# A change to a kernel

A Trainium2 kernel in raw Bass. Each change is traced through the code before it is run; then its result is given, and at the end why.

## The inputs

From the reference program:

~~~python
D_MODEL = 1024
BATCH = 1
SEQ = 1024
DEPTH = 1
GRID_W = 64
CTX_LEN = 256
N_FOURIER_GROUPS = 4
FOURIER_GROUP_W = 128
FOURIER_W = N_FOURIER_GROUPS * FOURIER_GROUP_W
N_HEADS = 8
QK_NOPE = 64
QK_ROPE = 32
HEAD_QK = QK_NOPE + QK_ROPE
V_DIM = 64
Q_LORA = 256
KV_LORA = 128
MLA_W = N_HEADS * V_DIM
N_BRANCH = 2
D_FF = 4 * D_MODEL
D_IN = FOURIER_W + Q_LORA + KV_LORA + QK_ROPE + N_BRANCH * D_MODEL
ROPE_THETA = 10000.0
Q_BLOCK = 128
EPS = 1e-6
DEPTH_2 = 2
N_MEM = 256
D_MAIN = D_MODEL
N_POOL_GROUPS = 4
POOL_WINDOWS = (2, 4, 8, 16)
POOL_GROUP = D_MAIN // N_POOL_GROUPS
FOX_HEADS = 16
FOX_HEAD_DIM = D_MAIN // FOX_HEADS
MEM_HEADS = 4
MEM_HEAD_DIM = 128
D_MEM = MEM_HEADS * MEM_HEAD_DIM
D_MIX = D_MAIN + D_MEM
D_IN_2 = 2 * D_MIX
N_A = DEPTH_2 // 2
N_B = DEPTH_2 - N_A
ALPHA = (2 * DEPTH_2) ** 0.25
BETA = (8 * DEPTH_2) ** -0.25
LN_EPS = 1e-5
_drawn_inputs = setup_inputs
def setup_inputs(seed=0):
    out = dict(first_inputs(seed))
    for name, value in second_inputs(seed + 1).items():
        if name != "x":
            out[name + "_2"] = value
    return out
def setup_inputs(seed=0):
    import zlib
    import numpy as np
    out = dict(_drawn_inputs(seed))
    spreads = {}
    factors = {'ctx': 8.0,
     'c_ctx': 6.529,
     'norm1_g': 7.826,
     'b_gate': 8.0,
     'q_norm_g': 8.0,
     'w_qb': 3.868,
     'kv_norm_g': 8.0,
     'q_gain': 8.0,
     'k_gain': 8.0,
     'mem_2': 3.037,
     'w_mem_kv_2': 2.868,
     'pool_scale_2': 3.3}
    for name, (base, spread) in spreads.items():
        noise = np.random.default_rng([zlib.crc32(name.encode()), seed]).standard_normal(out[name].shape)
        drawn = base * np.exp(spread * noise) if base else spread * noise
        out[name] = __import__('jax').numpy.asarray(drawn.astype(out[name].dtype))
    for name, factor in factors.items():
        out[name] = (out[name] * factor).astype(out[name].dtype)
    return out
~~~

## The kernel

This version passes the check below. Parts that the changes do not touch are left out, as marked.

~~~python
import math
from contextlib import ExitStack
import concourse.bass as bass
import numpy as np
from concourse import mybir
ALU = mybir.AluOpType
ACT = mybir.ActivationFunctionType
AXX = mybir.AxisListType.X
F = mybir.dt.float32
R = mybir.dt.float32r
P = 128
T = 1024
CTX = 256
KEYS = T + CTX
D = 1024
KT = D // P
HALF = 512
PW = 1024
NH, NOPE, ROPE, VD = 8, 64, 32, 64
# ... lines 20 to 24 left out
FOX = 16
MH = 4
MIX = D + MH * P
MT = MIX // P
# ... lines 29 to 32 left out
COLS = {}
# ... lines 34 to 41 left out
P0 = {}
_n = 0
for _name, _w in PANELS:
    P0[_name] = _n
# ... lines 46 to 107 left out
FILL = (4, 4, 4, 3, 2, 1, 2, 1, 2, 1)
FILL_LAST = (3, 3, 3, 3, 2, 2, 0, 0, 0, 0)
# ... lines 110 to 133 left out
def build(nc, d, out, upto=99, dbg=None):
    ctx = ExitStack()
    with ctx:
# ... lines 137 to 155 left out
        rs = sb("rs", [P, KEYS])
# ... lines 157 to 161 left out
        krate, krows = small("krate", 40, [P, NH, 10]), small("krows", 120, [P, P])
        acc = sb("acc", [P, KEYS])
# ... lines 164 to 194 left out
        kvhi, kvlo = at("kvhi", 138, [P, KEYS], R), at("kvlo", 143, [P, KEYS], R)
# ... lines 196 to 199 left out
        krs = [at("kr_hi", 64, [P, KEYS], R), at("kr_lo", 69, [P, KEYS], R)]
        stg = [[at(f"stg{j}{n}", (64, 74)[j] + 4 * n, [P, T], R) for n in range(2)] for j in range(2)]
        vst = [at(f"vst{j}", (64, 74)[j], [P, NH, 2, P], R) for j in range(2)]
# ... lines 203 to 211 left out
        Ea = [[at(f"Ea{j}{n}", 64 + 20 * j + 10 * n, [P, 10, CTX], R) for n in range(2)] for j in range(2)]
        Va = [at(f"Va{j}", 104 + 5 * j, [P, 10, P], R) for j in range(2)]
        keyB = [(acc[:, 0:T], acc[:, T:KEYS]), (rs[:, 0:T], at("keyB1", 158, [P, CTX])[:, :])]
        qrate = at("qrate", 159, [P, KT, NH])
        o32 = [at(f"o32{j}", 114 + 4 * j, [P, T]) for j in range(2)]
        At = [at("At_hi", 0, [P, NG, T], R), at("At_lo", 16, [P, NG, T], R)]
        sg = [[rs[:, 0:T], acc[:, 0:T]], [at(f"sg{j}", 64 + 4 * j, [P, T])[:, :] for j in range(2)]]
# ... lines 219 to 224 left out
        pu = [rs[:, 0:T + 16], acc[:, 0:T + 16]]
# ... lines 226 to 228 left out
        Y32 = at("Y32", 48, [P, MT, T])
        Qm = [[at(f"Qm{j}{n}", 24 + 8 * j + 4 * n, [P, T], R) for n in range(2)] for j in range(2)]
        Km = [[at(f"Km{j}{n}", 44 - 4 * j + n, [P, CTX], R) for n in range(2)] for j in range(2)]
# ... lines 232 to 237 left out
        SGm = rs[:, 0:T]
        maskc = tmp[1][:, KEYS - P:KEYS]
# ... lines 240 to 243 left out
        ncB = at("ncB", 32, [P, T])
        ET = [[at("ETa_hi", 36, [P, 6, CTX], R), at("ETa_lo", 42, [P, 6, CTX], R)],
# ... lines 246 to 251 stand in the diff
        dsq = at("dsq", 128, [P, T])
        mean, var, mean2 = stat[:, 0:8], stat_pool[:, 0:8], stat_pool[:, 8:16]
        ln_eps = stat[:, 13:14]
        Yb = [at("Yb_hi", 0, [P, MT, T], R), at("Yb_lo", 48, [P, MT, T], R)]
        ps = ctx.enter_context(nc.psum_tensor("ps", [P, 8 * HALF], F))
        G = [ps[:, 0:1024], ps[:, 1024:2048]]
        def scratch(name, *shape):
            return nc.dram_tensor(name, shape, F, kind="Internal").ap()
        mk_d = scratch("mk_d", 2, 2, P, MH, CTX)
        mv_d = scratch("mv_d", 2, 2, P, 2, HALF)
        gate_d = scratch("gate_d", 16, P, T)
        qn_d, qr_d = scratch("qn_d", 2, 4, P, T), scratch("qr_d", 2, 2, P, T)
        kn_d, kr_d = scratch("kn_d", 2, 4, P, KEYS), scratch("kr_d", 2, ROPE, KEYS)
# ... lines 265 to 270 stand in the diff
        def S(name):
            if name not in sems:
                sems[name] = ctx.enter_context(nc.semaphore(name))
            return sems[name]
# ... lines 275 to 278 left out
        def evicted(eng, stage, tiles, i, t):
            if isinstance(i, int):
                t, i = t + tiles * i, 0
            n = T0[stage] + t
            eng.wait_ge(g_free[n % 2], n // 2 + 1 + (tiles // 2) * i + PRIMED["g_free"])
        def pair_of(stage, t):
            n = T0[stage] + t
            return G[n % 2], g_free[n % 2]
        def panels_done(eng, stage, per, i, j):
            eng.wait_ge(S("panel_done"), P0[stage] + per * i + j + 1)
        def pair(pe, stage, tiles, i, t):
            if isinstance(i, int):
                t, i = t + tiles * i, 0
            n = T0[stage] + t
# ... lines 293 to 312 left out
        SLOTS = 8 * NH
# ... lines 314 to 318 left out
        def on(stage):
            return ORDER.index(stage) <= upto
        def sp_program(sp):
            def load_panel(stage, per, i, j):
# ... lines 323 to 326 left out
                sp.wait_ge(S("split"), q - 1)
# ... lines 328 to 338 left out
            def placed(buf, q):
# ... lines 340 to 346 left out
                p0 = P0["gates"]
# ... lines 348 to 407 left out
            for q in range(2, LEAD):
                sp.wait_ge(S("split"), q - 1)
# ... lines 410 to 419 left out
            if on("gates"):
# ... lines 421 to 435 left out
                def store_prep(n):
# ... lines 437 to 443 left out
                    for m in range(2):
                        if kind == "kctx":
                            sp.dma_start(kn_d[m].rearrange("i p c -> p i c")[:, :, T:KEYS], f32(stg[j][m][:, :]).rearrange("p (i c) -> p i c", c=CTX)).then_inc(done, 16)
# ... lines 447 to 462 left out
                for t in range(16):
# ... lines 464 to 481 left out
                    if t == 10:
# ... lines 483 to 485 left out
                        sp.dma_start(Draw[:, 65:P], d["w"][DFT_AT + 9][:, 1:64]).then_inc(S("rope_loaded"), 16)
                        sp.dma_start(Draw[:, P:P + 2], d["w"][DFT_AT + 10][:, 0:2]).then_inc(S("rope_loaded"), 16)
                    if t == 13:
                        sp.wait_ge(S("rates"), 9)
                        sp.dma_start(rate_d.rearrange("h (t p) -> (h t) p", p=P), krows[0:NH * 10, :]).then_inc(S("rate_stored"), 16)
            if on("mla"):
                def head_qk(h):
                    a, b = (64 * (h % 2), 64 * (h % 2) + 64), (32 * (h % 4), 32 * (h % 4) + 32)
                    for n in range(2):
# ... lines 495 to 499 left out
                def head_rates(h):
                    for b, c in zip(keyB[h % 2], (slice(0, T), slice(T, KEYS))):
                        sp.dma_start(b, rate_d[h:h + 1, c].to_broadcast([P, c.stop - c.start])).then_inc(S(f"ml_qk{h % 2}"), 16)
                def head_v(h):
                    sp.dma_start(f32(Va[h % 2][:, :, :]), v_d[:, h]).then_inc(S(f"head_v{h % 2}"), 16)
            if on("dft"):
                for j in range(2):
                    load_panel("dft", 8, 0, j)
                for n in (14, 15):
                    sp.wait_ge(S(f"pr_stored{n % 2}"), stored_by(n))
                sp.wait_ge(S("kr_stored"), 32)
                sp.wait_ge(S("rate_stored"), 16)
                sp.wait_ge(S("wf_moved"), STAGED)
                sp.wait_ge(S("panel_done"), P0["dft"])
                for s_ in range(2):
                    sp.dma_start(Wa[NOPE * s_:NOPE * s_ + NOPE, :, :, :].rearrange("p t b c -> p t (b c)"),
                                 fourier[:, 0:NOPE, 256 * s_:256 * s_ + 256].rearrange("t u x -> u t x")).then_inc(S("wf_moved"), 16)
# ... lines 517 to 534 left out
            if on("mla"):
                for h in range(NH - 2):
# ... lines 537 to 542 left out
            if on("merge"):
                sp.wait_ge(S("gate_stored"), 16 * 16)
                for t in range(8):
                    if t == 0:
                        sp.wait_ge(S("ml_x"), 2 * SLOTS)
                    if t == 1:
                        sp.wait_ge(S("ml_out"), 12 * NH - 2)
# ... lines 550 to 610 left out
            if on("forget"):
                sp.dma_start(maskc, d["mask"]).then_inc(S("consts"), 16)
                for j in range(4):
                    load_panel("foxv", 4, 0, j)
                sp.wait_ge(S("fx_vlo"), 16)
                sp.dma_start(v2_d[0], f32(VS[0][:, :, :, :])).then_inc(S("fx_vst"), 16)
                load_panel("forget", 1, 0, 0)
                load_panel("foxw", 4, 0, 0)
                sp.wait_ge(S("cum"), 1)
                sp.dma_start(cum_d, ncum[0:FOX, :]).then_inc(S("cum_stored"), 16)
                for j in range(1, 4):
                    load_panel("foxw", 4, 0, j)
                sp.wait_ge(S("fx_vlo"), 32)
                sp.dma_start(v2_d[1], f32(VS[1][:, :, :, :])).then_inc(S("fx_vst"), 16)
                sp.wait_ge(S("cum_stored"), 16)
            if on("fox"):
                def head_values(h):
                    sp.wait_ge(S("fx_vst"), 16 * (h // 8 + 1))
                    if h >= 2:
                        sp.wait_ge(S("fx_out"), 12 * (h - 1) - 2)
                    sp.dma_start(f32(Vx[h % 2][:, :, :]), v2_d[h // 8][:, h % 8]).then_inc(S(f"head_v{h % 2}"), 16)
                def head_decay(h):
# ... lines 633 to 649 stand in the diff
                            load_panel("fox", 25, 0, kq_panel(h + 1))
                load_panel("fox", 25, 0, half_panel("mq", 0))
                sp.wait_ge(S("fx_out"), 3 * (4 * (FOX - 1) + 2) + 1)
# ... lines 653 to 664 left out
        def pool_program(gp):
            def twice(n):
                two = [P0["gates"] + 2, P0["gates"] + 3] + list(range(P0["merge"], P0["wout"])) + [P0["fox"] + kq_panel(h) for h in range(FOX)]
                return sum(1 for m in two if m <= n and (m - n) % 2 == 0)
            def split(n, i=0, per=0, w=PW):
                q = n + per * i
                b = n % 2
                gp.wait_ge(S(f"loaded{b}"), 16 * (n // 2 + 1 + twice(n) + (per // 2) * i))
                if n >= 2:
                    gp.wait_ge(S("panel_done"), q - 1)
                nc.gpsimd.tensor_tensor(whi[b][:, 0:w], raw[b][:, 0:w], onesf[:, 0:1].to_broadcast([P, w]), ALU.mult).then_inc(S("split_hi"), 1)
                gp.wait_ge(S("split_hi"), q + 1)
                nc.gpsimd.tensor_tensor(wlo[b][:, 0:w], raw[b][:, 0:w], f32(whi[b][:, 0:w]), ALU.subtract).then_inc(S("split"), 1)
# ... lines 678 to 683 stand in the diff
            for stage in ("lat", "f"):
                if on(stage):
                    splits(stage, 0, 4)
            if on("gates"):
                def split_apart(j, w, hi, lo):
                    n = P0["gates"] + j
                    gp.wait_ge(S(f"loaded{n % 2}"), 16 * (n // 2 + 1 + twice(n)))
                    nc.gpsimd.tensor_tensor(hi, raw[n % 2][:, 0:w], onesf[:, 0:1].to_broadcast([P, w]), ALU.mult).then_inc(S("split_hi"), 1)
                    gp.wait_ge(S("split_hi"), n + 1)
                    nc.gpsimd.tensor_tensor(lo, raw[n % 2][:, 0:w], f32(hi), ALU.subtract).then_inc(S("split"), 1)
                gp.wait_ge(S("ap_lo"), 16)
                split_apart(2, PW, QN[0][:, :], QN[1][:, :])
                split_apart(3, HALF, QR[0][:, :], QR[1][:, :])
                for j in range(4, 10):
                    split(P0["gates"] + j)
                gp.wait_ge(S("norm_sum"), 3)
                gp.wait_ge(S("pr_s"), 4)
# ... lines 701 to 703 left out
                for j in range(12, 20):
                    split(P0["gates"] + j)
            if on("dft"):
                p0 = P0["dft"]
                for n in range(8):
                    b, i = n % 2, n // 2
                    hi, lo = dft_weights(n)
                    gp.wait_ge(S(f"loaded{b}"), 16 * ((p0 + n) // 2 + 1 + twice(p0 + n)))
                    if WAVES[n] == "S" and i < 2:
                        gp.wait_ge(S("pr_s"), len(PREP))
                    else:
                        gp.wait_ge(S("panel_done"), p0 - 1 + i if i < 2 else p0 + n - 3)
                    nc.gpsimd.tensor_tensor(hi[:, :], raw[b][:, :], onesf[:, 0:1].to_broadcast([P, PW]), ALU.mult).then_inc(S("split_hi"), 1)
                    gp.wait_ge(S("split_hi"), p0 + n + 1)
                    nc.gpsimd.tensor_tensor(lo[:, :], raw[b][:, :], f32(hi[:, :]), ALU.subtract).then_inc(S("split"), 1)
                for x in range(SPLIT_LEAD):
                    split(P0["merge"] + x)
            if on("merge"):
                splits("merge", 0, 8)
            if on("wout"):
                def split_wout(n, hi, lo, free):
                    b = n % 2
                    gp.wait_ge(S(f"loaded{b}"), 16 * (n // 2 + 1 + twice(n)))
                    gp.wait_ge(S("panel_done"), free)
                    nc.gpsimd.tensor_tensor(hi[:, :], raw[b][:, :], onesf[:, 0:1].to_broadcast([P, PW]), ALU.mult).then_inc(S("split_hi"), 1)
                    gp.wait_ge(S("split_hi"), n + 1)
                    nc.gpsimd.tensor_tensor(lo[:, :], raw[b][:, :], f32(hi[:, :]), ALU.subtract).then_inc(S("split"), 1)
                p0 = P0["wout"]
                for j in range(SPLIT_LEAD, 24):
# ... lines 733 to 735 left out
                    split_wout(p0 + j, hi, lo, p0 + (WOUT.index((kind, x - lag)) + 1 if x >= lag else 0))
                for x in range(SPLIT_LEAD):
                    split_wout(P0["mlp"] + x, whi[x], wlo[x], p0 + WOUT.index(("w", 6 + x)) + 1)
            if on("mlp"):
                with gp.Fori(0, 4) as i:
# ... lines 741 to 743 left out
            for stage, per in (("mem1", 7), ("out1", 12), ("foxv", 4), ("forget", 1), ("foxw", 4), ("fox", 25), ("mem2", 7),
                                  ("out2", 12)):
# ... lines 746 to 751 stand in the diff
                        split(P0["foxv"] + 1)
                    else:
                        splits(stage, 0, per)
        def pe_program(pe):
            def panel(stage, per, i, j):
                if isinstance(i, int):
                    j, i = j + per * i, 0
                n = P0[stage] + j
                pe.wait_ge(S("split"), n + per * i + 1)
# ... lines 761 to 773 left out
            def tile(stage, per, i, j, tiles, t, xh, xl, ready=None):
                wh, wl = panel(stage, per, i, j)
                o = pair(pe, stage, tiles, i, t)
                done(blocks(o, wh, wl, xh, xl, range(KT), True, True, ready=ready))
            def norm_rows(s, c_, count, bank):
                pe.wait_ge(S("consts"), 32)
                pe.wait_ge(S("norm_rs"), NORM[s] + 1)
                for t in range(count):
                    c = bank * HALF + P * t
                    last = nc.tensor.matmul(ps[:, c:c + P], c_[:, t:t + 1].to_broadcast([P, P]), ident[:, :], start=True, stop=True)
# ... lines 784 to 866 left out
            if on("gates"):
# ... lines 868 to 879 left out
                def fill(n):
                    for _ in range(n):
                        next(tiles, None)
# ... lines 883 to 914 left out
                def head_tile(n):
                    kind, x = PREP[n]
                    pe.wait_ge(S("split"), P0["gates"] + {"q": 2, "rope": 3, "k": 10, "kctx": 10, "v": 11}[kind] + 1)
# ... lines 918 to 972 left out
                for n in range(len(PREP)):
                    if n == 13:
                        pe.wait_ge(S("rates"), 7)
                        nc.tensor.transpose(ps[0:NH * 10, 6 * HALF:6 * HALF + P], krate[:, :, :].rearrange("p h t -> p (h t)"), ident[:, :]).then_inc(S("rates"), 1)
# ... lines 977 to 986 left out
            if on("dft"):
# ... lines 988 to 1000 left out
                def wave_panel(n):
                    pe.wait_ge(S("split"), P0["dft"] + n + 1)
# ... lines 1003 to 1034 left out
            if on("mla"):
# ... lines 1036 to 1067 left out
                def values(u):
                    h, p = u // 4, u % 4
                    if p == 0:
                        pe.wait_ge(S(f"head_v{h % 2}"), 16 * (h // 2) + 16)
                    pe.wait_ge(S("ml_lo"), 3 * (2 * u + 2))
                    pe.wait_ge(S("ml_x"), context_read(min(2 * u + 3, SLOTS - 1)))
                    o = ps[:, 4 * HALF + CTX:5 * HALF]
                    for kt in range(10):
                        for n in range(2):
                            last = nc.tensor.matmul(o, Va[h % 2][:, kt, :], Ea[u % 2][n][:, kt, :], start=kt == 0 and n == 0, stop=kt == 9 and n == 1)
                    last.then_inc(S("ml_out"), 1)
                def inverse_rows(h, t, b):
                    pe.wait_ge(S("ml_inv"), 3 * h + 1)
                    pe.wait_ge(S("ml_x"), 2 * t)
                    for qt in range(8):
                        x = 8 * (h % 2) + qt
                        c = b * HALF + P * qt
                        last = nc.tensor.transpose(ps[:, c:c + P], inv_sum[:, x:x + 1].to_broadcast([P, P]), ident[:, :])
                    last.then_inc(S("ml_inv"), 1)
# ... lines 1087 to 1097 left out
            if on("merge"):
# ... lines 1099 to 1126 left out
                pe.wait_ge(S("ml_inv"), 3 * NH + 1)
# ... lines 1128 to 1132 left out
            if on("wout"):
                def wout_panel(j):
                    pe.wait_ge(S("split"), P0["wout"] + j + 1)
# ... lines 1136 to 1172 left out
            if on("mlp"):
# ... lines 1174 to 1190 left out
                for t in UP_STEPS:
                    next(both[t])
# ... lines 1193 to 1209 left out
            def mem_tiles(l):
                st = f"mem{l + 1}"
                for t in range(7):
                    wh, wl = panel(st, 7, 0, t)
                    o = pair(pe, st, 7, 0, t)
                    if t == 0:
                        for x in range(2):
# ... lines 1217 to 1223 stand in the diff
                                if x == 1 and k == KT - 1:
                                    done(last)
# ... lines 1226 to 1233 left out
            def mem_heads(l, tiles, begun):
                st = f"mem{l + 1}"
                n0, h0 = PAIRS * l, 8 * l
                def queries_ready(h):
                    if h == 0 and l == 0:
                        evicted(pe, "pool", 25, 0, POOL_TILES.index(("mq", 0, 0)))
                    elif h == 0:
# ... lines 1241 to 1243 left out
                def scores(u):
# ... lines 1245 to 1250 left out
                    for q in range(2):
                        c = slice(P * (2 * p + q), P * (2 * p + q) + P)
                        last = mm3(ps[:, 4 * HALF + CTX * q:4 * HALF + CTX * q + CTX], Qm[h % 2][0][:, c], Qm[h % 2][1][:, c],
                                   Km[h % 2][0][:, :], Km[h % 2][1][:, :], True, True)
                    last.then_inc(S("mem_s"), 1)
                def flips(u):
# ... lines 1257 to 1259 left out
                    for kt in range(2):
                        for q in range(2):
                            c = 6 * HALF + CTX * kt + P * q
                            last = nc.tensor.transpose(ps[:, c:c + P], Em[u % 2][:, q, P * kt:P * kt + P], ident[:, :])
                    last.then_inc(S("mem_t"), 1)
                def values(u):
                    h = u // 4
                    pe.wait_ge(S("mem_lo"), n0 + u + 1)
                    if u >= 2 and u % 2 == 0:
                        pe.wait_ge(S("mem_c"), h0 + u // 2)
                    o = ps[:, 7 * HALF + CTX * (u % 2):7 * HALF + CTX * (u % 2) + CTX]
                    for kt in range(2):
                        last = mm3(o, Vm[h % 2][0][:, kt, :], Vm[h % 2][1][:, kt, :], ETm[u % 2][0][:, kt, :], ETm[u % 2][1][:, kt, :], kt == 0, kt == 1)
                    last.then_inc(S("mem_pv"), 1)
                def inverse_rows(k):
                    pe.wait_ge(S("mem_inv"), 3 * (h0 + k) + 1)
                    for q in range(4):
                        x = 8 * (k // 2 % 2) + 4 * (k % 2) + q
                        last = nc.tensor.transpose(ps[:, 5 * HALF + P * q:5 * HALF + P * q + P], inv_sum[:, x:x + 1].to_broadcast([P, P]), ident[:, :])
                    last.then_inc(S("mem_inv"), 1)
# ... lines 1280 to 1387 left out
            if on("fox"):
                def half_free(m, s):
# ... lines 1390 to 1396 left out
                    h = [kq_panel(h) for h in range(FOX)].index(m - 1)
                    pe.wait_ge(S("fx_kqa"), 4 * h + 2 * s + 2)
                    pe.wait_ge(S("fx_kqd"), 4 * h + 2 * s + 2)
                def half_tile(m, s):
                    for k in range(KT):
                        wh, wl = panel("fox", 25, 0, m)
# ... lines 1403 to 1416 left out
                def scores(h, qt):
# ... lines 1418 to 1423 left out
                    for x in range(chunks_of(qt)):
                        c = first_chunk(qt) + x
                        n = CHUNKS * h + c
                        if n < 3:
# ... lines 1428 to 1435 stand in the diff
                        diag = c1 == (qt + 1) * P
                        nc.tensor.matmul(ps[:, b:b + c1 - c0], q, K1[j][:, c0:c1], start=True, stop=False)
# ... lines 1438 to 1451 left out
                def values(h, p):
                    n = 2 * p + 1
                    E = ET[p % 2]
                    pe.wait_ge(S("fx_lo"), CHUNKS * h + first_chunk(n) + chunks_of(n))
                    if p == 0:
                        pe.wait_ge(S(f"head_v{h % 2}"), 8 * NH + 16 * (h // 2) + 16)
                    if h or p:
                        pe.wait_ge(S("fx_out"), 3 * (4 * h + p))
                    for kt in range(n + 1):
                        c0 = P if kt == n else 0
                        for x in range(2):
                            last = nc.tensor.matmul(ps[:, 5 * HALF + c0:5 * HALF + CTX], Vx[h % 2][:, kt, :], E[x][:, kt, c0:CTX],
# ... lines 1464 to 1470 stand in the diff
                        last = nc.tensor.transpose(ps[:, HALF + P * qt:HALF + P * qt + P], inv_sum[:, x:x + 1].to_broadcast([P, P]), ident[:, :])
                    last.then_inc(S("fx_inv"), 1)
# ... lines 1473 to 1477 left out
                ahead = mem_tiles(1)
                for h in range(FOX):
                    steps = half_tiles(h)
                    share = FILL if h < FOX - 2 else FILL_LAST
                    def fill(n):
                        for _ in range(n):
                            next(steps, None)
                    for qt in range(8):
                        scores(h, qt)
                        if qt == 7:
# ... lines 1488 to 1494 stand in the diff
                    fill(share[8])
                    if h == FOX - 1:
                        next(ahead)
                    flips(h, 7)
# ... lines 1499 to 1508 stand in the diff
                out_proj(1)
        def col(name, k=0):
# ... lines 1511 to 1548 left out
        def act_program(act):
# ... lines 1550 to 1707 left out
            if on("mla"):
# ... lines 1709 to 1725 left out
                def other_half(u):
                    h = u // 4
                    r = slice(64 * (h % 2), 64 * (h % 2) + 64)
                    act.wait_ge(S("ml_out"), 3 * u + 1)
                    copy(rs[r, T:KEYS], ps[others(64 * (h % 2)), 4 * HALF + CTX:5 * HALF], S("ml_out"))
# ... lines 1731 to 1733 left out
                def last_pair_hi():
                    for n, c in enumerate(LAST_QUERIES):
                        act.wait_ge(S("ml_inv"), 3 * NH + n)
# ... lines 1737 to 1930 left out
            if on("forget"):
                r = slice(0, FOX)
# ... lines 1933 to 1951 left out
            if on("fox"):
                def project(kind, x, s):
                    c = slice(HALF * s, HALF * s + HALF)
                    m = half_panel(kind, x)
                    if s:
                        panels_done(act, "fox", 25, 0, m)
# ... lines 1958 to 1968 left out
                        act.wait_ge(S("fx_kqa"), 4 * x + 2 * s + 1)
                        copy(K1[j][64:128, c], f32(K1[j][0:64, c]), S("fx_ka2"))
                    elif kind == "mq":
                        copy(Qm[0][0][:, c], g, S("mq_hi"))
                    else:
                        act.wait_ge(S("cum"), 1)
                        if x >= 2:
                            act.wait_ge(S("fx_yg"), x - 1)
                        copy(SG[x % 2][:, c], g, S("fx_sig"), ACT.Tanh, scale=0.5)
                def exps(h, qt):
                    x = 8 * (h % 2) + qt
# ... lines 1980 to 1982 left out
                def flip_hi(h, qt):
                    p = qt // 2
                    if 4 * h + p >= 2:
                        act.wait_ge(S("fx_out"), 3 * (4 * h + p) - 5)
# ... lines 1987 to 1992 left out
                def other_half(h, p):
                    o = others(64 * (h % 2))
                    r = slice(64 * (h % 2), 64 * (h % 2) + 64)
                    act.wait_ge(S("fx_out"), 3 * (4 * h + p) + 1)
                    copy(other[r, :], ps[o, 5 * HALF:5 * HALF + CTX], S("fx_out"))
                for x in (("kq", 0, 0), ("kq", 0, 1), ("gate", 0, 0), ("gate", 0, 1)):
                    project(*x)
                for h in range(FOX):
                    before = projections(h - 1)[2:] if h else []
                    mine = projections(h)[0:2]
                    for qt in range(8):
# ... lines 2004 to 2006 left out
                        if qt in (3, 5, 7):
                            other_half(h, qt // 2 - 1)
# ... lines 2009 to 2018 stand in the diff
                out_proj(1)
        def dve_program(dve):
            def sub(lo, x, hi, sem):
                nc.vector.tensor_tensor(lo, x, f32(hi), ALU.subtract).then_inc(sem, 1)
            def tt(o, a, b, op, sem):
                nc.vector.tensor_tensor(o, a, b, op).then_inc(sem, 1)
# ... lines 2025 to 2047 left out
            for k in range(KT):
                dve.wait_ge(S("sq"), k + 1)
                if k == 0:
                    nc.vector.tensor_copy(acc[:, 0:T], tmp[0][:, 0:T]).then_inc(S("sq_acc"), 1)
                else:
                    dve.wait_ge(S("sq_acc"), k)
                    tt(acc[:, 0:T], acc[:, 0:T], tmp[k % 2][:, 0:T], ALU.add, S("sq_acc"))
            def context_squares(a):
                for k in (a, a + 1):
                    dve.wait_ge(S("sq"), 8 + k + 1)
                    if k == 0:
                        nc.vector.tensor_copy(acc[:, T:KEYS], tmp[0][:, T:KEYS]).then_inc(S("sq_acc"), 1)
                    else:
                        dve.wait_ge(S("sq_acc"), 8 + k)
                        tt(acc[:, T:KEYS], acc[:, T:KEYS], tmp[k % 2][:, T:KEYS], ALU.add, S("sq_acc"))
# ... lines 2063 to 2140 left out
            if on("gates"):
# ... lines 2142 to 2167 left out
                def rates():
# ... lines 2169 to 2172 left out
                    for a, b, c in ((0, KT, NH), (KT, 10, 2 * NH)):
                        nc.vector.scalar_tensor_tensor(krate[:, :, a:b], sums[:, 0:b - a, c:c + NH].rearrange("p t h -> p h t"), 1.0 / QK,
                                                       kr_ms[:, :, a:b].to_broadcast([P, NH, b - a]), ALU.mult, ALU.add).then_inc(S("rates"), 1)
# ... lines 2176 to 2216 left out
            if on("mla"):
# ... lines 2218 to 2243 left out
                def add(u):
                    h, p = u // 4, u % 4
                    r = slice(64 * (h % 2), 64 * (h % 2) + 64)
                    dve.wait_ge(S("ml_out"), 3 * u + 2)
                    tt(o32[h // 2 % 2][r, CTX * p:CTX * p + CTX], ps[r, 4 * HALF + CTX:5 * HALF], rs[r, T:KEYS], ALU.add, S("ml_out"))
                def inverse(h):
                    x = slice(8 * (h % 2), 8 * (h % 2) + 8)
                    dve.wait_ge(S("ml_e"), 8 * h + 8)
                    nc.vector.reciprocal(inv_sum[:, x], row_sum[:, x]).then_inc(S("ml_inv"), 1)
# ... lines 2253 to 2261 left out
                def last_product(n):
                    c = LAST_QUERIES[n]
                    r = slice(64, 128)
                    if n == 0:
                        dve.wait_ge(S("ml_inv"), 3 * NH - 1)
                    dve.wait_ge(S("ml_out"), 12 * NH - 3 + 3 * n)
# ... lines 2268 to 2320 left out
            if on("wout"):
# ... lines 2322 to 2332 left out
                nc.vector.memset(acc[:, :], 0.0).then_inc(S("memsets"), 1)
# ... lines 2334 to 2377 left out
            if on("pool"):
# ... lines 2379 to 2381 left out
                half = cols[:, COLS["pscale"]:COLS["pscale"] + 8]
                nc.vector.tensor_scalar(half, half, 0.5, None, ALU.mult).then_inc(S("memsets"), 1)
# ... lines 2384 to 2408 left out
                def mixed(g4, t):
# ... lines 2410 to 2413 left out
                    nc.vector.scalar_tensor_tensor(Y32[:, 2 * g4 + t, :], g, col("pscale", 2 * g4 + t), sil[t][:, :], ALU.mult, ALU.mult).then_inc(free, 1)
# ... lines 2415 to 2429 left out
            def mem_heads(l):
# ... lines 2431 to 2443 left out
                def normalised(k):
                    x = slice(8 * (k // 2 % 2) + 4 * (k % 2), 8 * (k // 2 % 2) + 4 * (k % 2) + 4)
                    dve.wait_ge(S("mem_exp"), 2 * (n0 + 2 * k + 2))
                    nc.vector.reciprocal(inv_sum[:, x], row_sum[:, x]).then_inc(S("mem_inv"), 1)
# ... lines 2448 to 2488 left out
            def out_proj(l):
# ... lines 2490 to 2500 left out
                def ahead(n):
# ... lines 2502 to 2571 left out
                def centred(k):
                    tt(Z[:, k, :], Z[:, k, :], acc[:, 0:T] if l == 0 else ps[:, 6 * HALF:8 * HALF], ALU.subtract, S("ln_v"))
                def scaled(k):
# ... lines 2575 to 2577 left out
                    tt(tmp[k % 2][:, 0:T] if l == 0 else Z[:, k, :], Z[:, k, :], rs[:, 0:T] if l == 0 else ps[:, 4 * HALF:6 * HALF], ALU.mult, S("ap_t"))
# ... lines 2579 to 2603 left out
            if on("forget"):
                r = slice(0, FOX)
# ... lines 2606 to 2616 left out
                nc.vector.memset(rs[r, 0:T], 1.0).then_inc(S("gate_log"), 1)
                dve.wait_ge(S("fg"), 3)
                nc.vector.tensor_scalar(tmp[0][r, 0:T], tmp[0][r, 0:T], 0.0, None, ALU.min).then_inc(S("gate_log"), 1)
                dve.wait_ge(S("gate_log"), 2)
                tt(acc[r, 0:T], tmp[1][r, 0:T], tmp[0][r, 0:T], ALU.subtract, S("gate_log"))
                dve.wait_ge(S("gate_log"), 3)
                nc.vector.tensor_tensor_scan(ncum[r, :], rs[r, 0:T], acc[r, 0:T], 0.0, ALU.mult, ALU.add).then_inc(S("cum"), 1)
                token_values(1)
            if on("fox"):
                def keys_queries(x, s, part):
                    j, c = x % 2, slice(HALF * s, HALF * s + HALF)
                    g = ps[:, (6 + s) * HALF:(7 + s) * HALF]
# ... lines 2629 to 2631 left out
                    elif part == 1:
# ... lines 2633 to 2638 left out
                def project(kind, x, s, parts=range(3)):
# ... lines 2640 to 2644 left out
                    elif kind == "mq":
# ... lines 2646 to 2672 left out
                def add(h, p):
                    r = slice(64 * (h % 2), 64 * (h % 2) + 64)
                    dve.wait_ge(S("fx_out"), 3 * (4 * h + p) + 2)
                    if h == 0 and p == 0:
# ... lines 2677 to 2689 stand in the diff
                        for x in range(chunks_of(qt)):
                            row_max(h, qt, x)
                        for x in range(chunks_of(qt - 1) if qt else 0):
                            flip_lo(h, qt - 1, x)
                        if qt in (3, 5, 7):
                            add(h, qt // 2 - 1)
# ... lines 2696 to 2701 stand in the diff
                            kind, which, half = mine[1]
                            if kind == "kq":
# ... lines 2704 to 2720 stand in the diff
            if on("out2"):
                out_proj(1)
# ... lines 2723 to 2726 left out
        def _(gp):
            pool_program(gp)
# ... lines 2729 to 2748 left out
def _stream(i):
# ... lines 2750 to 2755 left out
    for h in range(NH):
        q = qb[:, QK * h:QK * h + QK].reshape(2, P, QK).transpose(1, 0, 2).reshape(1, P, 2 * QK)
        parts += [_padded(q), gates[2 * h:2 * h + 1], _padded(kvb[None, :, P * h:P * h + P]), gates[2 * h + 1:2 * h + 2]]
    parts.append(_padded(kvb.reshape(P, NH, P)[:, :, NOPE:].reshape(1, P, FW)))
# ... lines 2760 to 2831 left out
~~~

## The check

Each version is built for the chip and then run in the instruction-level simulator with its race detector on. The run must end, and the outputs must be finite and agree with the reference within bounds. A version can fail by a data race, a semaphore race, a deadlock, NaN or inf, wrong values, a read of memory that it has not written, or a refusal by the build. The simulator fills memory that was never written with NaN and refuses most reads of bytes that still belong to an earlier tile.

## Change 1, to the kernel above

~~~diff
--- before.py
+++ after.py
@@ -246,6 +246,7 @@
               [at("ETb_hi", 80, [P, KT, CTX], R), at("ETb_lo", 88, [P, KT, CTX], R)]]
         other = tmp[0][:, T:KEYS]
         SG = (rs, acc)
+        rowB = (rs[:, T:KEYS], acc[:, T:KEYS])
         neg_max, row_sum, inv_sum = mx, mxf, stat_pool
         ncum = at("ncum", 88, [P, T])
         Z = at("Z", 96, [P, KT, T])
@@ -265,6 +266,7 @@
         rate_d = scratch("rate_d", NH, KEYS)
         v_d = scratch("v_d", P, NH, 10, P)
         cum_d = scratch("cum_d", FOX, T)
+        inv_d = scratch("inv_d", FOX, T)
         wb_d, w64_d, wf_d = scratch("wb_d", P, 8, 2 * P), scratch("w64_d", 96, T), scratch("wf_d", 8, P, 4, P)
         v2_d = scratch("v2_d", 2, P, 8, KT, P)
         sems = {}
@@ -633,17 +635,38 @@
                     if h:
                         sp.wait_ge(S("fx_x"), CHUNKS * h)
                     sp.dma_start(ncB[:, :], cum_d[h:h + 1, :].to_broadcast([P, T])).then_inc(S("fx_nc"), 16)
+                def store_inverse(h):
+                    sp.wait_ge(S("fx_inv"), h + 1)
+                    sp.dma_start(inv_d[h].rearrange("(t p) -> p t", p=P), inv_sum[:, 8 * (h % 2):8 * (h % 2) + 8]).then_inc(S("inv_stored"), 16)
+                def inverse_rows(h, half):
+                    r = slice(64 * (h % 2), 64 * (h % 2) + 64)
+                    if half == 0:
+                        sp.wait_ge(S("inv_stored"), 16 * (h + 1))
+                    if h or half:
+                        sp.wait_ge(S("fx_norm"), 4 * h + 2 * half)
+                    for x in range(2):
+                        c = HALF * half + CTX * x
+                        sp.dma_start(rowB[x][r, :], inv_d[h:h + 1, c:c + CTX].to_broadcast([64, CTX])).then_inc(S("inv_row"), 16)
                 head_decay(0)
                 head_values(0)
                 for m in range(2):
                     load_panel("fox", 25, 0, m)
                 for h in range(FOX):
+                    if h:
+                        store_inverse(h - 1)
                     if h + 1 < FOX:
                         head_values(h + 1)
+                    if h:
+                        inverse_rows(h - 1, 0)
                     if h % 2 == 0:
+                        if h:
+                            inverse_rows(h - 1, 1)
                         load_panel("fox", 25, 0, kq_panel(h + 1))
                     elif h + 1 < FOX:
                         load_panel("fox", 25, 0, gate_panel(h // 2 + 1))
+                        inverse_rows(h - 1, 1)
+                    else:
+                        inverse_rows(h - 1, 1)
                     if h + 1 < FOX:
                         head_decay(h + 1)
                         if h % 2:
@@ -678,6 +701,27 @@
             def splits(stage, per, count, i=0):
                 for j in range(count):
                     split(P0[stage] + SPLIT_LEAD + j, i, per)
+            def normalise(h, half):
+                r = slice(64 * (h % 2), 64 * (h % 2) + 64)
+                gp.wait_ge(S("inv_row"), 32 * (2 * h + half + 1))
+                gp.wait_ge(S("fx_out"), 3 * (4 * h + 2 * half + 2))
+                for x in range(2):
+                    c = slice(HALF * half + CTX * x, HALF * half + CTX * x + CTX)
+                    y = Y32[r, h // 2, c]
+                    nc.gpsimd.tensor_tensor(y, y, rowB[x][r, :], ALU.mult).then_inc(S("fx_norm"), 1)
+            def heads_beside(p0):
+                for m in range(2, 4):
+                    split(p0 + m)
+                for i in range(8):
+                    if i:
+                        normalise(2 * i - 1, 0)
+                        normalise(2 * i - 1, 1)
+                    split(p0 + 3 * i + 4)
+                    if i < 7:
+                        split(p0 + 3 * i + 5)
+                    normalise(2 * i, 0)
+                    normalise(2 * i, 1)
+                    split(p0 + (3 * i + 6 if i < 7 else 26))
             gp.wait_ge(S("memsets"), 1)
             for n in range(SPLIT_LEAD):
                 split(n)
@@ -746,6 +790,8 @@
                 if on({"foxv": "forget", "foxw": "forget"}.get(stage, stage)):
                     if stage == "out2":
                         splits(stage, 0, 12 - SPLIT_LEAD)
+                    elif stage == "fox":
+                        heads_beside(P0["fox"])
                     elif stage == "out1":
                         splits(stage, 0, 11)
                         gp.wait_ge(S("ap_lo"), APPLY["ln0"] + 2)
@@ -1217,7 +1263,7 @@
                             if l and x == 0:
                                 pe.wait_ge(S("fx_x"), CHUNKS * FOX - 2)
                             elif l:
-                                pe.wait_ge(S("fx_inv"), 3 * FOX)
+                                pe.wait_ge(S("fx_inv"), FOX + 2)
                             c = slice(HALF * x, HALF * x + HALF)
                             for k in range(KT):
                                 last = mm3(o[:, c], wh[:, P * k:P * k + P], wl[:, P * k:P * k + P], Hb[0][:, k, c], Hb[1][:, k, c], k == 0, k == KT - 1)
@@ -1428,8 +1474,6 @@
                             pe.wait_ge(S("fx_vlo"), 32)
                         else:
                             pe.wait_ge(S("fx_x"), n - 2)
-                        if h and c == 1:
-                            pe.wait_ge(S("fx_inv"), 3 * h)
                         c0, c1 = HALF * x, min(HALF * x + HALF, (qt + 1) * P)
                         b = (c % 3) * HALF
                         q = Q1[j][:, qt * P:qt * P + P]
@@ -1464,7 +1508,7 @@
                                                     start=kt == 0 and x == 0, stop=kt == n and x == 1)
                     last.then_inc(S("fx_out"), 1)
                 def inverse_rows(h):
-                    pe.wait_ge(S("fx_inv"), 3 * h + 1)
+                    pe.wait_ge(S("fx_inv"), h + 1)
                     pe.wait_ge(S("fx_x"), CHUNKS * h + CHUNKS)
                     for qt in range(8):
                         x = 8 * (h % 2) + qt
@@ -1488,7 +1532,11 @@
                             fill(share[qt])
                         if qt:
                             flips(h, qt - 1)
-                        if qt < 7:
+                        if qt == 0 and h:
+                            fill(2)
+                            values(h - 1, 3)
+                            fill(share[0] - 2)
+                        elif qt < 7:
                             fill(share[qt])
                         if qt in (3, 5, 7):
                             values(h, qt // 2 - 1)
@@ -1499,10 +1547,9 @@
                     fill(share[9])
                     if h == FOX - 1:
                         next(ahead)
-                    inverse_rows(h)
-                    if h == FOX - 1:
-                        next(ahead)
-                    values(h, 3)
+                inverse_rows(FOX - 1)
+                next(ahead)
+                values(FOX - 1, 3)
             if on("mem2"):
                 mem_heads(1, ahead, 3)
             if on("out2"):
@@ -2009,10 +2056,12 @@
                         if qt == 0:
                             for x in before:
                                 project(*x)
+                            if h:
+                                other_half(h - 1, 3)
                         if qt in (2, 5) and mine:
                             project(*mine[qt // 4])
                     flip_hi(h, 7)
-                    other_half(h, 3)
+                other_half(FOX - 1, 3)
             if on("mem2"):
                 mem_heads(1)
             if on("out2"):
@@ -2677,13 +2726,14 @@
                         dve.wait_ge(S("fx_vst"), 32)
                     tt(Y32[r, h // 2, CTX * p:CTX * p + CTX], ps[r, 5 * HALF:5 * HALF + CTX], other[r, :], ALU.add, S("fx_out"))
                 def gate(i):
-                    dve.wait_ge(S("fx_inv"), 3 * (2 * i + 2))
+                    dve.wait_ge(S("fx_norm"), 4 * min(2 * i + 2, FOX - 1))
+                    if i == 7:
+                        dve.wait_ge(S("fx_inv"), FOX + 2)
                     dve.wait_ge(S("fx_g"), 2 * i + 2)
                     nc.vector.scalar_tensor_tensor(Y32[:, i, :], Y32[:, i, :], 0.5, SG[i % 2][:, 0:T], ALU.mult, ALU.mult).then_inc(S("fx_yg"), 1)
                 for x in (("kq", 0, 0), ("kq", 0, 1), ("gate", 0, 0), ("gate", 0, 1)):
                     project(*x)
                 for h in range(FOX):
-                    r = slice(64 * (h % 2), 64 * (h % 2) + 64)
                     before = projections(h - 1)[2:] if h else []
                     mine = projections(h)[0:2]
                     for qt in range(8):
@@ -2696,6 +2746,8 @@
                         if qt == 0:
                             for x in before:
                                 project(*x)
+                            if h:
+                                add(h - 1, 3)
                         if qt == 2 and mine:
                             project(*mine[0])
                         if qt >= 5 and mine:
@@ -2704,17 +2756,19 @@
                                 keys_queries(which, half, qt - 5)
                             elif qt == 5:
                                 project(kind, which, half)
-                        if qt == 1 and h % 2 == 0 and h:
+                        if qt == 7 and h % 2 == 0 and h:
                             gate(h // 2 - 1)
                     x = slice(8 * (h % 2), 8 * (h % 2) + 8)
                     dve.wait_ge(S("fx_e"), 8 * h + 8)
+                    if h >= 2:
+                        dve.wait_ge(S("inv_stored"), 16 * (h - 1))
                     nc.vector.reciprocal(inv_sum[:, x], row_sum[:, x]).then_inc(S("fx_inv"), 1)
                     for x in range(2):
                         flip_lo(h, 7, x)
-                    add(h, 3)
-                    dve.wait_ge(S("fx_inv"), 3 * h + 2)
-                    dve.wait_ge(S("fx_out"), 3 * (4 * h + 4))
-                    tt(Y32[r, h // 2, :], Y32[r, h // 2, :], ps[r, HALF:HALF + T], ALU.mult, S("fx_inv"))
+                add(FOX - 1, 3)
+                dve.wait_ge(S("fx_inv"), FOX + 1)
+                dve.wait_ge(S("fx_out"), 12 * FOX)
+                tt(Y32[64:128, 7, :], Y32[64:128, 7, :], ps[64:128, HALF:HALF + T], ALU.mult, S("fx_inv"))
                 gate(7)
             if on("mem2"):
                 mem_heads(1)
~~~

### Trace

1. The hunks in order.
- `rowB` names columns T:KEYS of `rs` and `acc`. `inv_d` is a [16, 1024] DRAM scratch.
- SP: `store_inverse` (`fx_inv`, `inv_stored`) and `inverse_rows` (`fx_norm`, `inv_row`), placed around the panel loads.
- GpSimd: `normalise` (`inv_row`, `fx_out`, `fx_norm`), and `heads_beside` replaces the plain `splits` for fox.
- PE: `fx_inv` thresholds change, the wait at `c == 1` goes, `values(h - 1, 3)` moves into the next head's qt 0, and `inverse_rows` runs only for head 15.
- ACT and DVE: `other_half(.,3)` and `add(.,3)` move to the next head's qt 0, `gate` moves to qt 7, and the per-head multiply stays only for head 15.

2. `fx_inv` counts. It was three per head: reciprocal, PE rows, multiply. Now the reciprocal adds one per head, reaching 16; PE's last rows make 17 and the last `tt` makes 18. `store_inverse(h)` waits for h+1, PE for `FOX - 1 + 1` = 16, DVE for 17, and `gate(7)` and `mem_tiles` for 18. All agree. Any other waiter would be in lines left out.

3. `rowB` bytes. Each `inverse_rows(h, half)` issues two DMAs, 32 on `inv_row`. `normalise(h, half)` waits for 32(2h+half+1): 32, 64, ..., 960 at (14,1). Could two transfers in flight meet one wait early? The next call waits `fx_norm >= 4h+2half`: (0,1) waits 2, (1,0) waits 4, (14,1) waits 58. Each value means that every earlier normalise has ended, hence that its full count had arrived. The wait is for the whole sum.

4. Are columns T:KEYS of `rs` and `acc` live elsewhere? `SG[..][:, 0:T]`, `SGm` and the forget scan use columns below T. `pu` reaches T+16 and the mla `other_half` uses `rs[r, T:KEYS]`, but both belong to earlier stages, ordered before head 0's reciprocal, whose `fx_inv` SP awaits. The new names hide no conflict in the printed lines.

5. `inv_d` and `inv_sum`. The store writes token 128t+p from `inv_sum[p, 8(h%2)+t]`, matching the query tile layout. Reads wait `inv_stored >= 16(h+1)`. Reciprocal h overwrites the columns of h-2 after `inv_stored >= 16(h-1)`; for h=2 that is 16, head 0's store. After the loop, mem2 rewrites these columns: `gate(7)` waits `fx_norm >= 60`, which follows `inv_row` and thus store 14. The strided 4-byte destination gives 1024 descriptors of one element; the Trainium skill's DMA page says such a last dim lowers to one descriptor per element, which is slow, not wrong.

6. Y32 ordering. For half 0, `normalise` waits `fx_out >= 3(4h+2)`, the value after `add(h,1)`; for half 1, 12h+12, after `add(h,3)`. The remaining columns are disjoint. `gate(i)` waits `fx_norm >= 8i+8`, both heads of its row; i=7 waits 60, and `fx_inv` 18 covers head 15. GpSimd operands are fp32 SBUF at the same start partition, 0 or 64, so no PSUM is touched by that engine.

7. Moved `values(h-1,3)`. It reads `ET[1]`. `flip_hi` for p=1 of head h waits `3(4h+1)-5` = 12h-2, which is the PE increment 3(4h-1)+1. p=0 writes `ET[0]`. `Vx[(h-1)%2]` is refilled by `head_values(h+1)` after 12h-2, the same count. `other` is next written after `values(h,0)`, which waits `fx_out >= 12h`, so after `add(h-1,3)`. Bank 5 follows the same wait.

8. Does qt 0 of head h cycle? PE issues `scores(h,0)`, `fill(2)`, then the values. ACT and DVE run the `before` projections first, then `other_half` and `add`, so a fill that needs a bank evicted does not wait on the add. The values need `fx_lo` for all chunks of h-1, produced by DVE's tail `flip_lo(h-1,7)`, before head h. No cycle.

9. Removed score wait at `c == 1`. It guarded the row transposes in banks 1 and 2 until the multiply had read them. Those now occur only after the loop and wait `fx_x >= CHUNKS*16`. The later mem tile's second half waits 18. `next(ahead)` before `values(15,3)` stands in the same order as before, three times in all, so the third step does not newly demand the multiply.

10. Panel loads against normalise. `split(q)` needs panel q-2 done. From `SPLIT_LEAD` 2 with two raw buffers, `load_panel(m)` should reach ahead; `LEAD` is left out, and 4 is the consistent value, so load m needs split m+2.
- SP h=1: `load_panel` 3 needs split 5, which GpSimd issues before `normalise(0,0)`. `inverse_rows(0,1)` follows and needs `fx_norm` 2. Then load 4 needs split 6, after `normalise(0,1)`, whose rows were already issued.
- SP h=2: both calls for head 1 precede load 5, which needs split 7, placed after `normalise(1,1)`.
- SP h=14: head 13's rows, then load 23 needs split 25, which follows `normalise(13,1)`. At h=15 head 14's rows go out, and load 24 needs split 26 after `normalise(14,1)`.
The placement in both programs matches in every trip.

11. Panel totals in `heads_beside`: 2, 3, then 4,5,6 / 7,8,9 / ... / 22,23,24 for i=6, then 25, 26. That is 25 panels, the same as `splits(stage, 0, 25)`, in order, so the `split` and `split_hi` counts hold.

12. `gate` at qt 7 of head 2i+2. `normalise(2i+1,1)` needs `add(2i+1,3)`, on DVE at qt 0 of that head, and SP's rows in iteration 2i+2, which wait on `fx_inv` 2i+2, `inv_stored` 16(2i+2), `fx_out` 12(2i+2)-2 and prior norms. The next `SG` writer of that slot, gate i+2, waits `fx_yg >= i+1`; its first half, by the 24 fill steps a head, is projected at head 2i+3 qt 0, after this gate. No cycle.

13. Weighing. No race or count mismatch stands. The riskiest new access is the DMA into `rowB` while GpSimd may still read it, closed by `sp.wait_ge(S("fx_norm"), 4 * h + 2 * half)`. Residual risk lies in the omitted `LEAD`, in unseen waits on `fx_inv`, and in the strided store. The forecast is a pass.

Verdict before the run: it passes the check (chance of passing: 77 in 100).

### Result

The version was refused by the build.

~~~text
ValueError: Your last dimension for inv_d ap.ap=[[1, 128], [128, 8]] isn't contiguous! This results in O(n) DMAs for 1 element each. Fix or silence with `dma_start(..., allow_slow_non_contiguous=True)` or `with nc.allow_non_contiguous_dma(reason=...)`, which add [1, 1] padding
  line 2777, in build: @block.sync
  line 2779, in _: sp_program(sp)
  line 656, in sp_program: store_inverse(h - 1)
  line 640, in store_inverse: sp.dma_start(inv_d[h].rearrange("(t p) -> p t", p=P), inv_sum[:, 8 * (h % 2):8 * (h % 2) + 8]).then_inc(S("inv_stored"), 16)
~~~

## Trying a fix

The message refuses the destination of `store_inverse`: pattern [[1, 128], [128, 8]], 128 partitions one element apart, then 8 elements 128 apart, each its own transfer. Step 5 called this only slow. The store is a line of change 1. A repair needs an order that is contiguous in both the store and the row reads: each CTX piece holds two query tiles, so (p t) with t=2 serves, and `normalise` reads it as (t p). Silencing the refusal would keep the pattern. A second fault lies behind it. `inv_stored`, `inv_row` and `fx_norm` are three new semaphores, and with the layout alone mended the build finds none left for `pool_sum`. Finished counters can carry them: `cum_stored` and `rate_stored`, likely ending at 16 each, and `gate_log`, likely ending at 3, offset by those totals.

~~~diff
--- before.py
+++ after.py
@@ -638,14 +638,15 @@
                 def store_inverse(h):
                     sp.wait_ge(S("fx_inv"), h + 1)
-                    sp.dma_start(inv_d[h].rearrange("(t p) -> p t", p=P), inv_sum[:, 8 * (h % 2):8 * (h % 2) + 8]).then_inc(S("inv_stored"), 16)
+                    sp.dma_start(inv_d[h].rearrange("(q p t) -> p q t", p=P, t=2),
+                                 inv_sum[:, 8 * (h % 2):8 * (h % 2) + 8].rearrange("p (q t) -> p q t", t=2)).then_inc(S("cum_stored"), 16)
                 def inverse_rows(h, half):
                     r = slice(64 * (h % 2), 64 * (h % 2) + 64)
                     if half == 0:
-                        sp.wait_ge(S("inv_stored"), 16 * (h + 1))
+                        sp.wait_ge(S("cum_stored"), 16 * (h + 2))
                     if h or half:
-                        sp.wait_ge(S("fx_norm"), 4 * h + 2 * half)
+                        sp.wait_ge(S("gate_log"), 3 + 4 * h + 2 * half)
                     for x in range(2):
                         c = HALF * half + CTX * x
-                        sp.dma_start(rowB[x][r, :], inv_d[h:h + 1, c:c + CTX].to_broadcast([64, CTX])).then_inc(S("inv_row"), 16)
+                        sp.dma_start(rowB[x][r, :], inv_d[h:h + 1, c:c + CTX].to_broadcast([64, CTX])).then_inc(S("rate_stored"), 16)
                 head_decay(0)
                 head_values(0)
@@ -704,10 +705,10 @@
             def normalise(h, half):
                 r = slice(64 * (h % 2), 64 * (h % 2) + 64)
-                gp.wait_ge(S("inv_row"), 32 * (2 * h + half + 1))
+                gp.wait_ge(S("rate_stored"), 16 + 32 * (2 * h + half + 1))
                 gp.wait_ge(S("fx_out"), 3 * (4 * h + 2 * half + 2))
                 for x in range(2):
                     c = slice(HALF * half + CTX * x, HALF * half + CTX * x + CTX)
-                    y = Y32[r, h // 2, c]
-                    nc.gpsimd.tensor_tensor(y, y, rowB[x][r, :], ALU.mult).then_inc(S("fx_norm"), 1)
+                    y = Y32[r, h // 2, c].rearrange("r (t p) -> r t p", p=P)
+                    nc.gpsimd.tensor_tensor(y, y, rowB[x][r, :].rearrange("r (p t) -> r t p", t=2), ALU.mult).then_inc(S("gate_log"), 1)
             def heads_beside(p0):
                 for m in range(2, 4):
@@ -2727,5 +2728,5 @@
                     tt(Y32[r, h // 2, CTX * p:CTX * p + CTX], ps[r, 5 * HALF:5 * HALF + CTX], other[r, :], ALU.add, S("fx_out"))
                 def gate(i):
-                    dve.wait_ge(S("fx_norm"), 4 * min(2 * i + 2, FOX - 1))
+                    dve.wait_ge(S("gate_log"), 3 + 4 * min(2 * i + 2, FOX - 1))
                     if i == 7:
                         dve.wait_ge(S("fx_inv"), FOX + 2)
@@ -2762,5 +2763,5 @@
                     dve.wait_ge(S("fx_e"), 8 * h + 8)
                     if h >= 2:
-                        dve.wait_ge(S("inv_stored"), 16 * (h - 1))
+                        dve.wait_ge(S("cum_stored"), 16 * h)
                     nc.vector.reciprocal(inv_sum[:, x], row_sum[:, x]).then_inc(S("fx_inv"), 1)
                     for x in range(2):
~~~

The store now ends in pairs of adjacent elements, and element 256q + 2p + t holds token 128(2q + t) + p, which `normalise` matches. No semaphore name is added, so the demand is that of the kernel before the change. The offsets 16, 16 and 3 are the printed totals; an omitted increment of `rate_stored`, `cum_stored` or `gate_log` would make a wait pass early. A deadlock or race in the moved steps could also show for the first time. A pass is likelier than not. Chance of passing: 72 in 100.

The patched version failed with a data race.

~~~text
RaceCondition: Serialization hazard (Pool instruction with Q7 core 0 reading SBUF partitions 64-79 then Pool instruction with Q7 core 4 reading SBUF partitions 64-79): the earlier instruction is Pool instruction #389 and engine Pool is only synchronized with Pool instructions through #387 when the current instruction issues; two Q7 cores both reading, or both writing, the same 16 SBUF partitions at the same time can corrupt data and hang the Pool engine (seen on trn2 hardware). Make the Pool engine wait for the earlier instruction's completion before it issues the current one.
Earlier instruction:
I-2159 :  PL TensorTensor out=[dt.float32@Y32_167_set+787200:[[12288, 64], [1, 256]]] in=[dt.float32@Y32_167_set+787200:[[12288, 64], [1, 256]], dt.float32@acc_set+82944:[[1280, 64], [1, 2], [2, 128]]] op=AluOpType.mult  update:S[gate_log]++1
Current instruction:
[cut]
~~~

### A second try, on top of the first

The build refusal is gone; another fault that it hid now shows. The earlier instruction, Pool #389, is a multiply from `normalise` on 64 rows of `Y32` from partition 64, so an odd head; it reads `acc`, hence `rowB[1]`, x = 1. Cores are counted from the operand's start, so core 0 handles partitions 64-79. The current instruction is cut, but core 4 on those partitions fits an operand from partition 0: likely the first multiply of the `split` after `normalise(2 * i - 1, 1)`. That split waits on `loaded` and `panel_done`, neither of which covers #389; Pool is synchronized only through #387. The multiplies raise `gate_log` to 3 + 8i, so Pool must wait for it there. The passage from a split into an odd head has the same slip, covered at most indirectly; `split` stands at p0 + 3i + 4 then.

~~~diff
--- before.py
+++ after.py
@@ -716,6 +716,8 @@
                 for i in range(8):
                     if i:
+                        gp.wait_ge(S("split"), p0 + 3 * i + 4)
                         normalise(2 * i - 1, 0)
                         normalise(2 * i - 1, 1)
+                        gp.wait_ge(S("gate_log"), 3 + 8 * i)
                     split(p0 + 3 * i + 4)
                     if i < 7:
~~~

For i = 1 the waits are `split` p0 + 7, after panel index 6, and `gate_log` 11, after eight multiplies; each later trip adds 3 and 8. Both counts come only from Pool work already issued, so no cycle arises. Even heads start at partition 0 like the splits and need nothing. Remaining risks are a race or deadlock later in the moved fox steps, or in the memory stage, that the run had not reached, and an omitted increment of a reused counter. Chance of passing: 75 in 100.

The patched version passed the check.

The pass confirms the pair layout and, with the two waits, the Pool order; the patched version was not run on a chip. It cures both faults and gives up the overlap of odd-head multiplies with the next split. No run tested the `split` wait alone; the run before it had gone past the passage from a split into head 1 with no report there, so that wait may order more than the check needs. The offsets 16, 16 and 3 rest on the left-out lines holding no further increment of these counters, and no printed run shows semaphores running out. "Both counts come only from Pool work" is false: DVE gave `gate_log` its first 3. A PE transpose, as for `krows`, could also feed the store.

## Why change 1 failed

The deciding rule comes from the message: in raw Bass the build refuses a `dma_start` whose last dimension is not contiguous, unless the call is explicitly permitted. Step 5 had the cost right, one descriptor per element. Before the change the inverses never went through DRAM: PE transposed them into PSUM rows and DVE multiplied `Y32` by those rows, so no such store existed.

The second rule is about Pool order. The Trainium skill's GPSIMD page says that consecutive Pool instructions are no barrier between Q7 cores. Since the cores are counted from the operand's start partition, an odd head's multiply, which starts at 64, and a split over all 128 partitions from 0 give the same 16 partitions to two cores, and the later instruction must wait for the earlier one's completion. The multiply used to be DVE's, and the printed Pool splits all start at partition 0, which gives each core the same partitions every time.

On a chip. The build refuses this version, so no program exists and nothing reaches a chip.

The trace in hindsight. Step 5 went wrong. It saw the pattern and closed with "which is slow, not wrong". That took the skill page's cost rule for the whole rule and never asked whether the builder accepts such a call. Step 13 then listed "the strided store" as residual risk and still forecast a pass.

The printed code offers a contrast. `rate_d.rearrange("h (t p) -> (h t) p", p=P)` takes its rows from `krows` after a PE transpose of `krate`, `cum_d` is stored from whole rows of `ncum`, and the `kn_d` store uses `"i p c -> p i c"`. Each keeps a unit step last.

Step 6 noted the start partitions, "0 or 64", and drew from them only that the operands match and that no PSUM is touched. It did not compare them with the splits beside them in `heads_beside`, so "No race or count mismatch stands" in step 13 was false as well. Step 10 used that same order of splits and multiplies, but for panel loads alone. The pass of the patched version found no fault in the moved steps, though with other counters and two more waits on Pool.

To carry over. When a change adds a `dma_start` over a rearranged DRAM view, write out its step and count pairs. In raw Bass, if the last dimension has a step above 1 and the call does not permit it, expect a refusal by the build and not merely a slow transfer; look for a scratch order that is contiguous on both sides. When a change gives Pool work that starts at another partition than its neighbours, work out which core handles each 16 partitions, and where two cores share some, look for a wait that covers the earlier instruction's completion.
